# A change to a kernel

A Trainium2 kernel in raw Bass. Each change is traced through the code before it is run; then its result is given, and at the end why.

## The inputs

From the reference program:

~~~python
D_MODEL = 1024
BATCH = 1
SEQ = 1024
DEPTH = 1
DEC_BATCH = 8
DEC_SEQ = 8
PAST_LEN = 4096
PAGE_SIZE = 128
HG_HEADS = 4
HG_DIM = 128
HG_WIDTH = HG_HEADS * HG_DIM
HG_CHUNK = 64
LB_FLOOR = 1e-30
S5_GROUP = 16
S5_GROUPS = 32
S5_WIDTH = S5_GROUP * S5_GROUPS
S5_STATE = 64
NSA_HEADS = 8
NSA_KV = 2
NSA_REP = NSA_HEADS // NSA_KV
HEAD_DIM = 64
NSA_WIDTH = NSA_HEADS * HEAD_DIM
CMP_LEN = 32
CMP_STRIDE = 16
CMP_HIDDEN = 128
SEL_BLOCK = 64
SEL_TOPN = 16
SEL_QBLK = 64
WINDOW = 512
WIN_QBLK = 128
N_BUCKETS = 32
MAX_DIST = 128
N_BRANCH = 3
BR_WIDTH = 512
D_FF = -(-8 * D_MODEL // (3 * 256)) * 256
KV_W = NSA_KV * HEAD_DIM
IN_SPLITS = (HG_WIDTH, HG_WIDTH, HG_WIDTH, HG_WIDTH, S5_WIDTH, NSA_WIDTH, KV_W, KV_W, KV_W, KV_W, KV_W, KV_W, 3 * NSA_HEADS, D_MODEL, D_MODEL, D_MODEL)
N_IN = sum(IN_SPLITS)
IN_OFFSETS = tuple(sum(IN_SPLITS[:i + 1]) for i in range(len(IN_SPLITS) - 1))
NEG = -1e30
FORCE = 1e9
F32 = jnp.float32
~~~

The reference program's inputs, by name, type and shape:

~~~text
x_prompt: float32 [1, 1024, 1024]
x_sample: float32 [8, 8, 1024]
cache_nsa_kv: float32 [1, 320, 128, 4, 2, 64]
cache_win_kv: float32 [1, 8, 512, 2, 2, 64]
state_hgrn: float32 [1, 8, 4, 128, 128]
state_s5_re: float32 [1, 8, 32, 64]
state_s5_im: float32 [1, 8, 32, 64]
page_table: int32 [8, 32]
norm_mix: float32 [1, 1024]
w_in: float32 [1, 1024, 6936]
hg_lb_logits: float32 [1, 512]
hg_out_norm: float32 [1, 128]
s5_a_re: float32 [1, 32, 64]
s5_a_im: float32 [1, 32, 64]
s5_log_dt: float32 [1, 32]
s5_b_re: float32 [1, 32, 64, 16]
s5_b_im: float32 [1, 32, 64, 16]
s5_c_re: float32 [1, 32, 16, 64]
s5_c_im: float32 [1, 32, 16, 64]
s5_d: float32 [1, 512]
s5_w_glu: float32 [1, 512, 512]
nsa_qk_norm: float32 [1, 4, 64]
cmp_pe: float32 [1, 2, 32, 64]
cmp_w1: float32 [1, 2, 2048, 128]
cmp_w2: float32 [1, 2, 128, 64]
rel_bias: float32 [32, 8]
w_branch: float32 [1, 3, 512, 1024]
w_out: float32 [1, 1024, 1024]
norm_ffn: float32 [1, 1024]
w_gate_up: float32 [1, 1024, 5632]
w_down: float32 [1, 2816, 1024]
~~~

## The kernel

This version passes the check below. Parts that the changes do not touch are left out, as marked.

~~~python
import concourse.bass as bass
from concourse import mybir
from contextlib import ExitStack, contextmanager
import numpy as np
F32 = mybir.dt.float32
I32 = mybir.dt.int32
ACT = mybir.ActivationFunctionType
ALU = mybir.AluOpType
AX = mybir.AxisListType
P = 128
BANK = 512
D = 1024
KD = D // P
TP = 1024
SB, ST = 8, 8
T = TP + SB * ST
PAST = 4096
# ... lines 18 to 20 left out
HD = 64
NH, NG, NR = 8, 2, 4
# ... lines 23 to 25 left out
NTOK = 2328
TOK_CHUNK = NTOK // 6
C_SU, C_HI, C_NQ, C_KV, C_NGATE = 0, 512, 1024, 1536, 2304
R_HQ, R_HF, R_HG, R_GATES = 0, 512, 1024, 1536
NQKV = 512 + 768
STRIP = 2048
STRIP_AT = 1023
SKEW = STRIP + NH * ST
N_BUCKETS, MAX_DIST, WINDOW = 32, 128, 512
CMP_HID, CMP_STRIDE, CMP_LEN = 128, 16, 32
# ... lines 36 to 44 left out
R32 = mybir.dt.float32r
# ... lines 46 to 49 left out
    pe.matmul(out, w_lo, x_hi, start=first, stop=False)
    pe.matmul(out, w_hi, x_lo, start=False, stop=False)
    return pe.matmul(out, w_hi, x_hi, start=False, stop=last)
class GateWeights:
    def __init__(self, nc, ctx, new_sem):
        self.last_feat = new_sem("last_feat")
        self.token_hi = ctx.enter_context(nc.sbuf_tensor("wt_hi", [P, 2, KD, TOK_CHUNK], R32))
        at = nc.sbuf_base - 4 * 2 * KD * TOK_CHUNK
        shape, n = [P, 2, KD, P], 4 * 2 * KD * P
        assert 2 * n <= 4 * 2 * KD * TOK_CHUNK
        self.w = nc.alloc_sbuf_tensor_at("gw", shape, F32, offset=at)
        self.lo = nc.alloc_sbuf_tensor_at("gw_lo", shape, R32, offset=at)
        self.hi = nc.alloc_sbuf_tensor_at("gw_hi", shape, R32, offset=at + n)
# ... lines 63 to 73 left out
def project_stage(nc, gates, w_gates, x_t, g_mix, x, x_lo, x_hi, w_feat, w_tok, feat_out, tok_out, a_re, a_im, log_dt, b_in, c_in, d_in, h0_in, ident_in, s5_rows, h_prompt, h_sample):
# ... lines 75 to 80 left out
    with ExitStack() as ctx:
        new_sem = ctx.enter_context(stage_semaphores(nc))
        sb = lambda name, shape: ctx.enter_context(nc.sbuf_tensor("np_" + name, shape, F32))
        sb_r = lambda name, shape: ctx.enter_context(nc.sbuf_tensor("np_" + name, shape, R32))
        sem = lambda name, ahead=0: new_sem("np_" + name, ahead)
        rstd = sb("rstd", [P, T])
        sq = sb("sq", [P, 2, T])
# ... lines 88 to 109 left out
        ident = sb("ident", [P, P])
        h_end_p = sb("h_end_p", [P, 2, NPR, 1])
        h_end_s = sb("h_end_s", [P, 2, NPR, SB])
        ps = ctx.enter_context(nc.psum_tensor("np_ps", [P, 8, BANK], F32))
# ... lines 114 to 124 left out
        x_in, gain_in, ones_set, squared, sq_used = [sem(f"x_in{k}") for k in range(KD)], sem("gain_in"), sem("ones_set"), sem("squared"), sem("sq_used")
# ... lines 126 to 135 left out
        S = {n: sem("s_" + n) for n in
             ("par_in tab_in rows_in grouped u_tr u_copied step_set exp_in exp_done sin_in sin_done w_set wt_tr wt_copied ca_set k_mm k_copied toep_zero toep_in "
              "x_mm x_copied h_set y_mm y_sum gelu y_tr y_copied stored h_stored").split()}
        NF = w_feat.shape[0]
        NT = w_tok.shape[0]
# ... lines 141 to 152 left out
        def _(sp):
# ... lines 154 to 162 left out
            def load_rows(q):
                stored = NTL * (1 if (q + 1) * QW <= TOK_CHUNK else 2)
                for r in range(RING):
                    sp.wait_ge(t_out[r], 16 * len(range(r, stored, RING)))
                if q >= 1:
                    sp.wait_ge(S["grouped"], 2 * q)
                cols = slice(q * QW, (q + 1) * QW)
                sp.dma_start(rows_in, tok_out[0:TP, cols].rearrange("(c s) n -> c s n", s=SC)).then_inc(S["rows_in"], 16)
                sp.dma_start(small_rows, tok_out[TP:T, cols].rearrange("(c s) n -> c s n", s=SC)).then_inc(S["rows_in"], 16)
# ... lines 172 to 698 left out
ENG = mybir.EngineType
def page_ids(nc, table, at, n, engine, n_pages):
    _, ids = nc.values_load_multi_w_load_instructions(table[0:1, at:at + n], engines=(engine,), min_val=0, max_val=n_pages - 1,
                                                      skip_runtime_bounds_check_because="every transfer checks its own address")
    return ids
class CompressWeights:
    TOP = 229344 - 4 * (2 * 16 * CMP_HID + 2 * 16)
    def __init__(self, nc, new_sem):
        def at(name, shape, offset, dt=F32):
            return nc.alloc_sbuf_tensor_at("cw_" + name, shape, dt, offset=offset)
        n = 4 * 2 * 16 * CMP_HID
        self.w1 = at("w1", [P, 2, 16, CMP_HID], self.TOP)
        self.w1_lo = at("w1_lo", [P, 2, 16, CMP_HID], self.TOP, R32)
        self.pe_cols = at("pe_cols", [P, 2, 16], self.TOP + n)
        self.loaded = new_sem("cw_loaded")
# ... lines 714 to 719 stand in the diff
        R2, NB = 2 * NH * ST, PAST // CMP_STRIDE - 1
        self.table = sb("table", [1, SB * PAST // P], I32)
        self.ident = sb("ident", [P, P])
        self.rep = sb("rep", [R2, R2])
        self.pick = sb("pick", [R2, NH])
        self.gates_in = sb("gates_in", [R2, SB // 2, 3 * NH])
        self.q_diag = sb("q_diag", [P, SB, NH * ST])
        self.new_k = sb("new_k", [P, 2, SB * ST])
        self.near = sb("near", [R2, 264])
        self.win_bias = sb("win_bias", [R2, WINDOW + ST])
        self.cmp_bias = sb("cmp_bias", [R2, NB])
# ... lines 731 to 737 stand in the diff
    NCHK = PAST // CMP_STRIDE
    NPG = PAST // P
    PU = TP // 256
    PCHK = TP // CMP_STRIDE
    RAW = NCHK + 2
    NB = NCHK - 1
# ... lines 744 to 752 left out
    units = [NU if b < SB else PU for b, s in steps]
    groups = [n // 2 for n in units]
    before = [sum(groups[:k]) for k in range(NST + 1)]
# ... lines 756 to 769 left out
    nth = {what: n for n, what in enumerate(turns)}
    with ExitStack() as ctx:
# ... lines 772 to 808 stand in the diff
        rows_in, rows_stored = [sem(f"rows_in{n}") for n in range(3)], [sem(f"rows_stored{n}") for n in range(3)]
# ... lines 810 to 812 left out
        ctx.enter_context(nc.allow_non_contiguous_dma(reason="small strided tables, once"))
# ... lines 814 to 820 stand in the diff
            sp.wait_ge(table_in, 16)
            def load_rows(t):
                t0, tn = TILES[t]
                if t >= 3:
                    sp.wait_ge(rows_stored[t % 3], 32 * (t // 3))
                    sp.wait_ge(tr, nth[("rows", t - 3, 1)] + 1)
                sp.dma_start(rows[0:tn, t % 3].rearrange("p h d -> p (h d)"), tok[t0:t0 + tn, C_NQ:C_NQ + NQKV]).then_inc(rows_in[t % 3], 16)
            def load_gates(x):
                for h in range(2):
                    sp.dma_start(st.gates_in[h * R + x * ST:h * R + (x + 1) * ST], tok[TP:T, C_NGATE:C_NGATE + 24].rearrange("(b h q) x -> h q b x", h=2, q=ST)[h]).then_inc(tables_in, 16)
            def load_tables(h):
                sp.wait_ge(skewed_set, 32)
                at = slice(h * R, (h + 1) * R)
                def skewed_rows(w, lo, *dims):
                    return bass.AP(tensor=skewed.tensor, offset=skewed[w, R - ST + lo:R - ST + lo + 1].offset, ap=[[SKEW - 1, R], *dims])
                sp.dma_start(st.near[at], skewed_rows(0, STRIP_AT - 256, [1, 264])).then_inc(tables_in, 16)
                sp.dma_start(st.win_bias[at], skewed_rows(1, STRIP_AT - WINDOW, [1, WINDOW + ST])).then_inc(tables_in, 16)
                lo = STRIP_AT - (PAST - (CMP_LEN - 1)) + CMP_STRIDE * CMP_FAR
                sp.dma_start(st.cmp_bias[at, CMP_FAR:].unsqueeze(2), skewed_rows(0, lo, [CMP_STRIDE, NB - CMP_FAR], [1, 1])).then_inc(tables_in, 16)
            def load_queries():
                sp.wait_ge(turned_stored, 16 * NTL)
                sp.wait_ge(pad_set, 2)
                for h in range(NH):
                    g = h // NR
# ... lines 845 to 858 stand in the diff
                        load_rows(2 * b - 1)
                    if u == 14 and 2 <= b and 2 * b < NTL:
                        load_rows(2 * b)
                    if u == 8 and b == 1:
                        for dst, src in ((st.rep[:], rep_in), (st.pick[:], pick_in)):
# ... lines 864 to 870 left out
            for u in range(PU):
                sp.wait_ge(paired_set, NU * SB + u - SLOTS + 1)
                sp.dma_start(pages[:, u], tok[u * 256:(u + 1) * 256, C_KV:C_KV + 256].rearrange("(p t) c -> p t c", t=2)).then_inc(unit_in[u], 16)
# ... lines 874 to 889 left out
        def _(pool):
            pool.memset(eps[:], EPS)
            pool.memset(raw_hi[:, :, :, :, NCHK:RAW].bitcast(F32), 0.0)
            pool.memset(raw_lo[:, :, :, :, NCHK:RAW].bitcast(F32), 0.0).then_inc(pad_set, 1)
            def store_rows(t):
# ... lines 895 to 898 left out
                pool.dma_start(qkv[t0:t0 + tn, :], r).then_inc(rows_stored[t % 3], 16)
# ... lines 900 to 910 stand in the diff
                        store_rows(2 * b - 2)
                if b == 0:
# ... lines 913 to 919 stand in the diff
            for g in range(NG):
                act.dma_start(k_norm[g * HD:(g + 1) * HD], qk_norm[1:2, :].rearrange("o d -> d o")).then_inc(const_in, 16)
            act.dma_start(buckets[:], rel_ext).then_inc(hot_in[0], 16)
            for n in range(2):
                act.dma_start(hot[:, n], HOT[:, n * BANK:(n + 1) * BANK]).then_inc(hot_in[n], 16)
# ... lines 925 to 937 stand in the diff
            def square(k):
# ... lines 939 to 941 left out
                act.activation(sq[:, 0:16 * units[k]], keys_of(k), ACT.Square).then_inc(squared, 1)
            def take_root(k):
                n = 16 * units[k]
# ... lines 945 to 947 left out
                act.activation(rt[:, 0:n], ps[:, 6, NCHK:NCHK + n], ACT.Sqrt, bias=eps[:, 0:1]).then_inc(root, 1)
# ... lines 949 to 960 left out
            def skew_strips(w):
                for n in range(2):
                    act.wait_ge(strip_stored[n], 16 * (NSTRIP // 4) * (w + 1))
                rows_of = bass.AP(tensor=skewed.tensor, offset=skewed[w, R - ST:R - ST + 1].offset, ap=[[ST * (SKEW - 1), NH], [SKEW, ST], [1, STRIP]])
                act.dma_start(rows_of, strips[w].unsqueeze(1).to_broadcast([NH, ST, STRIP])).then_inc(skewed_set, 16)
# ... lines 966 to 974 stand in the diff
                if 3 <= i < NST + 3 and steps[i - 3][1] == 0:
                    square(i - 3)
                for m in range(groups[i] if i < NST else 0):
# ... lines 978 to 982 left out
                    for g in range(2):
                        last = act.activation(raw_hi[:, i % 2, g, :, 32 * m:32 * m + 32].rearrange("p j (u c) -> p u j c", u=2),
                                              ps[:, at % 4, :].rearrange("p (u g c j) -> p u g j c", u=2, g=2, c=16)[:, :, g], ACT.Copy)
# ... lines 986 to 1002 left out
            act.wait_ge(copied, 16 * (NH + 1))
# ... lines 1004 to 1010 stand in the diff
                    pe.wait_ge(taken, n - 3)
                return n % 4
            def turn(k, m):
                b, s = steps[k]
                pe.wait_ge(paired_set, NU * b + 2 * m + 2)
                x = bank_for(("unit", k, m))
                for u in range(2):
                    for g in range(2):
                        last = pe.transpose(ps[:, x, (2 * u + g) * P:(2 * u + g + 1) * P],
                                            paired[:, 2 * m + u, 2 * s + g].rearrange("p t d -> p (t d)"), ident[:])
# ... lines 1021 to 1033 left out
            def out(k):
                b, s = steps[k]
                n = 16 * units[k]
                if k == 0:
                    pe.wait_ge(const_in, N_CONST)
                pe.wait_ge(gelu_done, k + 1)
                if k >= 2:
                    pe.wait_ge(out_copied, k - 1)
                if s == 0:
                    for g in range(2):
                        last = pe.matmul(ps[g * HD:(g + 1) * HD, 6, 0:n], w2[:, 0], hid[:, 0, g, 0:n], start=True, stop=True)
                else:
                    for c in range((n + P - 1) // P):
                        w = min(P, n - c * P)
                        for g in range(2):
                            last = pe.matmul(ps[0:w, 7, (2 * c + g) * HD:(2 * c + g + 1) * HD], hid[:, 1, g, c * P:c * P + w], w2[:, 1], start=True, stop=True)
                last.then_inc(out_mm, 1)
            def variance(k):
# ... lines 1052 to 1062 stand in the diff
            for k in range(NST + 3):
                if k >= NST:
# ... lines 1065 to 1070 left out
                n = 16 * units[k]
                if k < 2:
                    pe.wait_ge(w1_split, k + 1)
                pe.wait_ge(taken, nth[("unit", k, groups[k] - 1)] + 1)
                if k >= 2:
                    pe.wait_ge(gelu_done, k - 1)
# ... lines 1077 to 1093 left out
        def _(dve):
            def copy_out(k):
# ... lines 1096 to 1098 left out
                if s == 0:
                    if k >= 2:
                        dve.wait_ge(root, k // 2)
                    dve.tensor_copy(kt_all[:, b] if b < SB else kp[:], ps[:, 6, 0:n]).then_inc(out_copied, 1)
                elif b < SB:
                    dve.tensor_copy(v_all[:, b].rearrange("p c d -> p (c d)"), ps[:, 7, 0:2 * P]).then_inc(out_copied, 1)
# ... lines 1105 to 1136 left out
            def take_rows(t):
# ... lines 1138 to 1140 left out
                for x, (h0, hn) in enumerate(((0, 4), (4, 2))):
                    at = nth[("rows", t, x)]
                    dve.wait_ge(tr, at + 1)
                    dve.tensor_copy(turned[:, h0:h0 + hn, 0:tn], ps[:, at % 4, 0:hn * P].rearrange("p (h t) -> p h t", t=P)[:, :, 0:tn]).then_inc(taken, 1)
            def take_strip(n):
                at = nth[("strip", n)]
                dve.wait_ge(tr, at + 1)
# ... lines 1148 to 1157 stand in the diff
                    at = nth[("unit", i, m)]
                    dve.wait_ge(hi_set, before[i] + m + 1)
# ... lines 1160 to 1171 left out
                    if m == min(5, n_groups - 1):
                        if i >= 2:
                            copy_out(i - 2)
# ... lines 1175 to 1180 stand in the diff
                    if i < NST + 2:
                        copy_out(i - 2)
                    if i - 4 < NST and steps[i - 4][1] == 0:
                        normalise(i - 4)
def sample_attention_stage(nc, cache, win_cache, qkv, overlap_in, st, out_t):
    NB = PAST // CMP_STRIDE - 1
    NPG = PAST // P
    NS = PAST // 64 + 1
# ... lines 1189 to 1196 left out
    with ExitStack() as ctx:
        new_sem = ctx.enter_context(stage_semaphores(nc))
        sb = lambda name, shape, dt=F32: ctx.enter_context(nc.sbuf_tensor("sa_" + name, shape, dt))
        sem = lambda name, ahead=0: new_sem("sa_" + name, ahead)
# ... lines 1201 to 1212 left out
        gates = sb("gates", [R2, NP2, 3])
# ... lines 1214 to 1220 left out
        rep, pick, ident, table = st.rep, st.pick, st.ident, st.table
        gates_in, q_diag, new_k, near, win_bias, cmp_bias, kt_all, v_all = st.gates_in, st.q_diag, st.new_k, st.near, st.win_bias, st.cmp_bias, st.cmp_kt, st.cmp_v
        overlap = sb("overlap", [P, 2, NS])
        ps = ctx.enter_context(nc.psum_tensor("sa_ps", [P, 8, BANK], F32))
# ... lines 1225 to 1228 left out
        turned, copied = sem("turned"), sem("copied")
        sc_mm, sc_taken = sem("sc_mm"), sem("sc_taken")
        cs_neg, cs_exp, cs_norm, cpt_tr, cpt_copied = (sem(n) for n in "cs_neg cs_exp cs_norm cpt_tr cpt_copied".split())
        blk_mm, blk_copied, oc_taken, rep_mm, rep_copied = (sem(n) for n in "blk_mm blk_copied oc_taken rep_mm rep_copied".split())
        ws_neg, ws_exp, ow_mm, ow_taken = (sem(n) for n in "ws_neg ws_exp ow_mm ow_taken".split())
        sel_neg, sel_exp, os_part, out_set, ot_tr, ot_copied, stored = (sem(n) for n in "sel_neg sel_exp os_part out_set ot_tr ot_copied stored".split())
        block = ctx.enter_context(nc.Block())
        ctx.enter_context(nc.allow_non_contiguous_dma(reason="small strided tables, once"))
        NT = NPG // 4 + 1
# ... lines 1238 to 1250 left out
        def _(sp):
            for p in range(NP2):
# ... lines 1253 to 1256 left out
                for n in range(NCK):
                    for h in range(2):
# ... lines 1259 to 1262 left out
                        ids = page_ids(nc, table, (2 * p + h) * NPG + 4 * n, 3, ENG.SP, cache.shape[0])
# ... lines 1264 to 1266 left out
        def _(pool):
            for p in range(NP2):
                for n in range(NCK):
                    if p >= 2:
                        pool.wait_ge(os_part, (p - 2) * NT + n + 1)
                    for h in range(2):
                        ids = page_ids(nc, table, (2 * p + h) * NPG + 4 * n, 4, ENG.Pool, cache.shape[0])
# ... lines 1274 to 1598 left out
class GluInputs:
    NK = 4
    TOP = 229344 - 4 * (2 * KD * T + P)
    def __init__(self, nc, new_sem):
        self.act_in = nc.alloc_sbuf_tensor_at("tr_act_in", [P, 2, KD, T], F32, offset=self.TOP)
        self.act_in_r = nc.alloc_sbuf_tensor_at("tr_act_in_r", [P, 2, KD, T], R32, offset=self.TOP)
        self.ident = nc.alloc_sbuf_tensor_at("tr_ident", [P, P], F32, offset=self.TOP + 4 * 2 * KD * T)
        flat = self.act_in[:].rearrange("p s k t -> p (s k t)")
        part = lambda k, n: flat[:, k * T:k * T + n]
        self.y = self.act_in[:, 0, self.NK:2 * self.NK]
        self.rows = part(KD, len(TILES) * 512).rearrange("p (n c) -> p n c", c=512)
        self.w = part(KD + 6, self.NK * 512).rearrange("p (k n) -> p k n", n=512)
        self.loaded = new_sem("glu_loaded")
        self.last_rows = new_sem("last_rows")
# ... lines 1613 to 1616 left out
def prompt_attention_stage(nc, ahead, ahead_in, heads_t, qkv, tok, copies, copies_w, kt_cmp, v_cmp, ident_in, out_rows):
    NT = TP // P
# ... lines 1619 to 1621 left out
    with ExitStack() as ctx:
        new_sem = ctx.enter_context(stage_semaphores(nc))
        sb = lambda name, shape: ctx.enter_context(nc.sbuf_tensor("pa_" + name, shape, F32))
# ... lines 1625 to 1629 left out
        v_all = sb("v_all", [P, 3, NT, P])
        vc = sb("vc", [NB, P])
        ident = sb("ident", [P, P])
# ... lines 1633 to 1638 left out
        gates = sb("gates", [P, NT, 3, NH])
# ... lines 1640 to 1642 left out
        ps = ctx.enter_context(nc.psum_tensor("pa_ps", [P, 8, BANK], F32))
        S = {n: new_sem("pa_" + n) for n in
             ("keys_in values_in gates_in gate_exp sel_mm win_mm sel_neg win_neg exp_done pt_tr pt_copied o_mm o_read tile_set passed anyc k_zero k_hi k_split q_hi q_split").split()}
# ... lines 1646 to 1651 left out
        def at(n):
            return n // NT, ORDER[n % NT]
# ... lines 1654 to 1770 left out
        def _(act):
# ... lines 1772 to 1795 left out
            for h in range(NH):
                for n in range(h * NT, (h + 1) * NT):
# ... lines 1798 to 1806 left out
                    act.activation(s_sel[:, n % 2, 0:hi], s_sel[:, n % 2, 0:hi], ACT.Exp, bias=c[:, 0:1], accum_out=c[:, 5:6]).then_inc(S["exp_done"], 1)
                    act.wait_ge(S["win_neg"], n + 1)
                    act.activation(s_win[:, n % 2, 0:nw], s_win[:, n % 2, 0:nw], ACT.Exp, bias=c[:, 1:2], accum_out=c[:, 6:7]).then_inc(S["exp_done"], 1)
                    act.activation(s_win[:, n % 2, 5 * P:5 * P + NB], s_win[:, n % 2, 5 * P:5 * P + NB], ACT.Exp, bias=c[:, 2:3], accum_out=c[:, 4:5]).then_inc(S["exp_done"], 1)
            copy_probs(NH * NT - 1)
        @block.vector
        def _(dve):
# ... lines 1814 to 1830 left out
            def bias_and_max(n):
# ... lines 1832 to 1836 left out
                table, far_w = tables[:, h % 2], far[:, h % 2]
# ... lines 1838 to 1881 left out
            for h in range(NH):
                for n in range(h * NT, (h + 1) * NT):
# ... lines 1884 to 1886 left out
                    if n % NT == NT // 2 + 1 and h + 1 < NH:
# ... lines 1888 to 1894 stand in the diff
    LEVELS = 7
    OWN = 3
    NEED = 8
    with ExitStack() as ctx:
        new_sem = ctx.enter_context(stage_semaphores(nc))
        sb = lambda name, shape: ctx.enter_context(nc.sbuf_tensor("hg_" + name, shape, F32))
# ... lines 1901 to 1922 left out
        ident = sb("ident", [P, P])
        own = sb("own", [SB * ST, SB])
        ones = sb("ones", [P, P])
        ps = ctx.enter_context(nc.psum_tensor("hg_ps", [P, 8, BANK], F32))
# ... lines 1927 to 1929 left out
        CHUNKS = 3 * KD // NHG
        gw_in, g_out = [new_sem("hg_gw_in0"), new_sem("hg_gw_in1", 16)], [new_sem("hg_g_out0"), new_sem("hg_g_out1")]
        gw_split, g_mm, g_copied = new_sem("hg_gw_split", 1), new_sem("hg_g_mm", 6), new_sem("hg_g_copied", 3)
        g_free = new_sem("hg_g_free", 2)
        assert nc.sbuf_base <= ahead_weights.TOP
        S = {n: new_sem("hg_" + n, 1 if n in ahead else 0) for n in
# ... lines 1936 to 1947 left out
        def _(sp):
            for dst, src in ((lb[:, 0], lb_logits), (gain[:], out_gain), (ident[:], ident_in)):
                sp.dma_start(dst, src).then_inc(S["const_in"], 16)
            sp.dma_start(masks[:], masks_in).then_inc(S["stored"], 16)
            sp.dma_start(own[:], own_in).then_inc(S["state_stored"], 16)
            def load_gate_weights(h, m):
                sp.wait_ge(g_mm, h * (3 * CHUNKS) + (3 * (m + 1)))
                sp.sem_inc(S["passed"], 1)
                sp.dma_start(gw[:, m % 2], w_gates[h * CHUNKS + m]).then_inc(gw_in[m % 2], 16)
            sp.wait_ge(gates.last_feat, 32)
            def head(h, more):
                sp.wait_ge(S["raw_used"], h * 3 + 1)
                sp.sem_inc(S["passed"], 1)
                for n, row in enumerate((R_HQ, R_HF, R_HG)):
                    sp.dma_start(raw[:, n], feat[bass.ds(h * P + row, P), :]).then_inc(S["raw_in"], 16)
# ... lines 1963 to 1966 left out
                sp.dma_start(v[:, 0:NTL], tok[0:TP, bass.ds(h * P + C_HI, P)].rearrange("(n p) c -> p n c", p=P)).then_inc(S["v_in"], 16)
                sp.dma_start(v[0:SB * ST, NTL], tok[TP:T, bass.ds(h * P + C_HI, P)]).then_inc(S["v_in"], 16)
                sp.wait_ge(S["s_new_set"], h + 1)
                sp.sem_inc(S["passed"], 1)
                sp.dma_start(state0[:], state_in[:, bass.ds(h, 1)].rearrange("b o d v -> (o d) b v")).then_inc(S["state_in"], 16)
                if not more:
                    ahead_weights.load(sp, *ahead_in)
                for m in range(2, CHUNKS + more):
                    load_gate_weights(h, m)
# ... lines 1976 to 1981 stand in the diff
        def _(pool):
            pool.memset(ones[:], 1.0).then_inc(S["ones_set"], 1)
            def split_weights(h, m):
                s = m % 2
                pool.wait_ge(gw_in[s], h * (16 * CHUNKS // 2) + 16 * (m // 2 + s))
                pool.sem_inc(S["passed"], 1)
                pool.tensor_copy(gw_hi[:, s], gw[:, s])
                pool.drain()
                pool.tensor_tensor(gw_lo[:, s], gw[:, s], gw_hi[:, s], ALU.subtract).then_inc(gw_split, 1)
            def head(h, more):
                for m in range(CHUNKS):
                    s = m % 2
                    if m + 1 < CHUNKS + more:
# ... lines 1995 to 2000 stand in the diff
                head(h, 1)
            head(NHG - 1, 0)
        @block.scalar
        def _(act):
            act.wait_ge(S["lb_sub"], 1)
            act.activation(lb[:, 1], lb[:, 1], ACT.Exp).then_inc(S["lb_exp"], 1)
            def copy_gates(h, first, last):
                for m, c in (divmod(n, 3) for n in range(first, last)):
                    s, (a, z) = m % 2, THIRDS[c]
                    if c == 0:
                        act.wait_ge(g_free, h * CHUNKS + (m + 1))
                    act.wait_ge(g_mm, h * (3 * CHUNKS) + (3 * m + c + 7))
                    act.activation(g_stage[:, s, a:z], ps[:, 5 + c, 0:z - a], ACT.Copy).then_inc(g_copied, 1)
# ... lines 2014 to 2019 left out
            def head(h, more):
# ... lines 2021 to 2025 left out
                for n in range(3):
                    act.wait_ge(S["tr"], h * 3 + (n + 1))
                    if n < 2:
                        act.activation(k_rows[:, 4 * n:4 * n + 4].rearrange("p a d -> p (a d)"), ps[:, n, :], ACT.Copy).then_inc(S["rows_copied"], 1)
                    else:
                        act.activation(k_rows[0:SB * ST, NTL], ps[0:SB * ST, 2, 0:P], ACT.Copy).then_inc(S["rows_copied"], 1)
# ... lines 2032 to 2035 left out
                if more:
                    copy_gates(h, LAST, LAST + 1)
                act.wait_ge(S["var_set"], h + 1)
# ... lines 2039 to 2052 stand in the diff
                head(h, True)
            head(NHG - 1, False)
        @block.tensor
        def _(pe):
            def gate_pieces(h, first, last):
                for m, c in (divmod(n, 3) for n in range(first, last)):
                    s, (a, z) = m % 2, THIRDS[c]
                    if c == 0:
                        pe.wait_ge(gw_split, h * CHUNKS + (m + 1))
                    pe.wait_ge(g_copied, h * (3 * CHUNKS) + (3 * m + c + 1))
# ... lines 2063 to 2065 left out
            def head(h, more):
                gate_pieces(h, 0, AT_START)
                pe.wait_ge(S["const_in"], 48)
# ... lines 2069 to 2102 left out
                pe.wait_ge(S["state_in"], h * 16 + 16)
# ... lines 2104 to 2113 left out
                if more:
                    gate_pieces(h, 3 * CHUNKS - 1, 3 * CHUNKS)
                pe.wait_ge(S["sq_done"], h * 3 + 3)
                pe.wait_ge(S["o_copied"], h + 2)
                for n, (a, z) in enumerate(COLS):
                    last = pe.matmul(ps[:, (3, 4, 2)[n], 0:z - a], ones[:], rstd[:, a:z], start=True, stop=True)
# ... lines 2120 to 2125 stand in the diff
        @block.vector
        def _(dve):
            dve.wait_ge(S["const_in"], 48)
# ... lines 2129 to 2162 left out
            with dve.Fori(0, NHG) as h:
# ... lines 2164 to 2170 left out
                dve.drain().then_inc(S["raw_used"], 3)
                dve.tensor_tensor(q_pre[:], q[:], f[:], ALU.mult)
                dve.drain().then_inc(S["level_set"], 1)
                for n in range(LEVELS):
# ... lines 2175 to 2178 left out
                    shape = [P, m >> (n + 1), 2 ** n]
# ... lines 2180 to 2195 left out
                dve.tensor_tensor(v_own[:], v[0:SB * ST, NTL:NTL + 1].to_broadcast([SB * ST, SB, P]), own[:].unsqueeze(2).to_broadcast([SB * ST, SB, P]), ALU.mult).then_inc(S["v_own_set"], 1)
                dve.wait_ge(S["u_mm"], h + 1)
                dve.wait_ge(S["state_in"], h * 16 + 16)
# ... lines 2199 to 2226 left out
def trunk_stage(nc, glu, x_t, feat, a_t, c_rows, c_t, w_branch, w_out, w_gu, w_down, g_ffn, x1_t, y_t):
    with ExitStack() as ctx:
        new_sem = ctx.enter_context(stage_semaphores(nc))
        sb = lambda name, shape, dt=F32: ctx.enter_context(nc.sbuf_tensor("tr_" + name, shape, dt))
        sem = lambda name, ahead=0: new_sem("tr_" + name, ahead)
        act_in, act_in_r, ident, NK = glu.act_in, glu.act_in_r, glu.ident, glu.NK
# ... lines 2233 to 2237 left out
        ps = ctx.enter_context(nc.psum_tensor("tr_ps", [P, 8, BANK], F32))
# ... lines 2239 to 2248 left out
        ssq, sq = wide[:, 21], wide[:, 22:24]
# ... lines 2250 to 2263 left out
        const_in, rows_in, c_in, br_in = sem("const_in"), sem("rows_in"), sem("c_in"), sem("a_in")
# ... lines 2265 to 2355 left out
        def _(pe):
# ... lines 2357 to 2414 left out
            for h in range(2):
# ... lines 2416 to 2420 left out
                first = 0
                if h == 0:
# ... lines 2423 to 2433 left out
                    first = 1
# ... lines 2435 to 2540 left out
        def _(dve):
# ... lines 2542 to 2631 left out
            dve.wait_ge(const_in, 16)
# ... lines 2633 to 2693 left out
def build_program(nc, i, o):
    def scratch(name, *shape):
        return nc.dram_tensor(name, shape, F32, kind="Internal").ap()
    feat = scratch("proj_feat", R_GATES + 3 * D, T)
    tok = scratch("proj_tok", T, NTOK)
# ... lines 2699 to 2704 left out
    cmp_kt = scratch("cmp_kt", P, TP // CMP_STRIDE - 1)
    cmp_v = scratch("cmp_v", TP // CMP_STRIDE - 1, P)
    attn_rows = scratch("attn_rows", TP, 512)
    hgrn_t = scratch("hgrn_t", 512, T)
# ... lines 2709 to 2726 stand in the diff
    with stage_semaphores(nc) as new_sem:
        glu = GluInputs(nc, new_sem)
        prompt_attention_stage(nc, glu, (s5_rows, i["s5_w_glu"], i["ident"]), heads_t, qkv, tok, copies, copies_w, cmp_kt, cmp_v, i["ident"], attn_rows)
        trunk_stage(nc, glu, i["x_t"], feat, hgrn_t, attn_rows, sample_t, i["w_branch"], i["w_out"], i["w_gate_up"], i["w_down"], i["g_ffn"], x1_t, o["y_t"])
# ... lines 2731 to 2736 left out
def shape_constants():
    f4 = np.float32
    dist = STRIP_AT - np.arange(STRIP)
    onehot = np.zeros((N_BUCKETS + 1, 2, STRIP), f4)
    for w in range(2):
        bad = (dist < 0) | ((dist >= WINDOW) if w else False)
        onehot[rel_buckets(dist), w, np.arange(STRIP)] = 1
        onehot[:, w, bad] = 0
        onehot[N_BUCKETS, w, bad] = NEG
# ... lines 2746 to 2751 left out
    levels = np.zeros((P, 7, P // 2), f4)
# ... lines 2753 to 2781 left out
    at = np.cumsum([0] + widths)
# ... lines 2783 to 2835 left out
~~~

## The check

Each version is built for the chip and then run in the instruction-level simulator with its race detector on. The run must end, and the outputs must be finite and agree with the reference within bounds. A version can fail by a data race, a semaphore race, a deadlock, NaN or inf, wrong values, a read of memory that it has not written, or a refusal by the build. The simulator fills memory that was never written with NaN and refuses most reads of bytes that still belong to an earlier tile.

## Change 1, to the kernel above

~~~diff
--- before.py
+++ after.py
@@ -714,6 +714,27 @@
     def load(self, engine, w1_in, pe_in):
         for dst, src in ((self.w1[:], w1_in), (self.pe_cols[:], pe_in)):
             engine.dma_start(dst, src).then_inc(self.loaded, 16)
+class CompressFirst:
+    PAIRED = 42080
+    W1_HI = PAIRED + 4 * PAST // 256 * 8 * HD
+    PAGES = 102528
+    SLOTS = PAST // 512
+    def __init__(self, nc, new_sem):
+        at = nc.alloc_sbuf_tensor_at
+        self.ident = at("st_ident_first", [P, P], F32, offset=17536)
+        self.paired = at("cc_paired", [P, PAST // 256, 4, 2, HD], F32, offset=self.PAIRED)
+        self.w1_hi = at("cc_w1_hi", [P, 2, 16, CMP_HID], R32, offset=self.W1_HI)
+        self.pages = at("cc_pages", [P, self.SLOTS, 2, 256], F32, offset=self.PAGES)
+        self.hid_bias = at("cc_hid_bias", [P, 2], F32, offset=self.PAGES - 32)
+        self.ids = at("cc_first_ids", [1, PAST // P], I32, offset=self.PAGES + 4 * self.SLOTS * 512)
+        self.ids_in, self.ident_read = new_sem("cc_ids_in"), new_sem("cc_ident_read")
+        self.unit_in, self.paired_set = [new_sem(f"cc_unit_in{u}") for u in range(self.SLOTS)], new_sem("cc_paired_set")
+        self.pe_done, self.w1_hi_set = new_sem("cc_pe_done"), new_sem("cc_w1_hi_set")
+    def load_unit(self, engine, cache, ids, u):
+        for j in range(2):
+            engine.dma_start(self.pages[64 * j:64 * j + 64, u % self.SLOTS], cache[ids[j]].rearrange("(p t) c -> p t c", t=2)[:, :, 0:256]).then_inc(self.unit_in[u % self.SLOTS], 16)
+    def pair(self, pool, u):
+        return pool.tensor_copy(self.paired[:, u], self.pages[:, u % self.SLOTS].rearrange("p t (s d) -> p s t d", d=HD)).then_inc(self.paired_set, 1)
 class SampleTables:
     def __init__(self, nc, ctx):
         sb = lambda name, shape, dt=F32: ctx.enter_context(nc.sbuf_tensor("st_" + name, shape, dt))
@@ -731,7 +752,7 @@
         self.cmp_kt = sb("cmp_kt", [P, SB, PAST // CMP_STRIDE])
         self.cmp_v = sb("cmp_v", [P, SB, 2, P])
 CMP_FAR = 192
-def compress_stage(nc, cache, page_table, tok, weights, w2_in, qk_norm, mean_in, ident_in, rep_in, pick_in, rel_ext, onehot,
+def compress_stage(nc, cache, page_table, tok, weights, cc, w2_in, qk_norm, mean_in, ident_in, rep_in, pick_in, rel_ext, onehot,
                    win_cache, st, kt_out, v_out, rows_out, qkv, heads_t, strips, skewed, copies, copies_w, win_p, win_s):
     NU = PAST // 256
     SLOTS = NU // 2
@@ -772,37 +793,38 @@
         new_sem = ctx.enter_context(stage_semaphores(nc))
         sb = lambda name, shape, dt=F32: ctx.enter_context(nc.sbuf_tensor("cc_" + name, shape, dt))
         sem = lambda name: new_sem("cc_" + name)
-        pages = sb("pages", [P, SLOTS, 2, 256])
-        paired = sb("paired", [P, NU, 4, 2, HD])
+        pages, paired, w1_hi = cc.pages, cc.paired, cc.w1_hi
+        assert nc.sbuf_base == cc.PAIRED
+        sb("first", [P, NU * 8 * HD + 2 * 16 * CMP_HID])
+        hid = sb("hid", [P, 2, 2, NCHK])
+        row_sq = sb("row_sq", [P, 12, HD])
+        turned = sb("turned", [P, 6, P])
+        sq = sb("sq", [P, NCHK])
+        assert nc.sbuf_base <= cc.PAGES - 32
+        sb("pages_at", [P, (cc.PAGES - nc.sbuf_base) // 4 + SLOTS * 512])
         raw_hi = sb("raw_hi", [P, 2, 2, 8, RAW], R32)
         raw_lo = sb("raw_lo", [P, 2, 2, 8, RAW], R32)
-        w1_hi = sb("w1_hi", [P, 2, 16, CMP_HID], R32)
         w2 = sb("w2", [P, 2, HD])
-        hid_bias = sb("hid_bias", [P, 2])
-        hid = sb("hid", [P, 2, 2, NCHK])
         k_norm = sb("k_norm", [P, 1])
         mean = sb("mean", [P, P])
         eps = sb("eps", [P, 1])
-        sq = sb("sq", [P, NCHK])
         rt = sb("rt", [P, NCHK])
         kp = sb("kp", [P, PCHK])
         vp = sb("vp", [PCHK, P])
         rows = sb("rows", [P, 3, NHD, HD])
-        row_sq = sb("row_sq", [P, 12, HD])
         ssq = sb("ssq", [P, 12])
         rstd = sb("rstd", [P, 12])
         gain = sb("gain", [P, 4, HD])
-        turned = sb("turned", [P, 6, P])
         buckets = sb("buckets", [N_BUCKETS + 1, NH])
         hot = sb("hot", [N_BUCKETS + 1, 2, BANK])
         strip_out = sb("strip_out", [NH, 2, BANK])
         assert nc.sbuf_base <= weights.TOP
-        w1, w1_lo, pe_cols = weights.w1, weights.w1_lo, weights.pe_cols
-        ident, table, kt_all, v_all = st.ident, st.table, st.cmp_kt, st.cmp_v
+        w1, w1_lo = weights.w1, weights.w1_lo
+        ident, table, kt_all, v_all = cc.ident, st.table, st.cmp_kt, st.cmp_v
         ps = ctx.enter_context(nc.psum_tensor("cc_ps", [P, 8, BANK], F32))
-        ident_read, const_in, gain_in, table_in, pe_done, hid_bias_set = (sem(n) for n in "ident_read const_in gain_in table_in pe_done hid_bias_set".split())
-        w1_hi_set, w1_split, pad_set = sem("w1_hi_set"), sem("w1_split"), sem("pad_set")
-        unit_in, paired_set = [sem(f"unit_in{u}") for u in range(SLOTS)], sem("paired_set")
+        const_in, gain_in, table_in = (sem(n) for n in "const_in gain_in table_in".split())
+        w1_split, pad_set = sem("w1_split"), sem("pad_set")
+        unit_in, paired_set = cc.unit_in, cc.paired_set
         tr, hi_set, taken = sem("tr"), sem("hi_set"), sem("taken")
         hid_mm, gelu_done, out_mm, out_copied = sem("hid_mm"), sem("gelu_done"), sem("out_mm"), sem("out_copied")
         squared, var_mm, root, normed, stored = sem("squared"), sem("var_mm"), sem("root"), sem("normed"), sem("stored")
@@ -814,7 +836,7 @@
         block = ctx.enter_context(nc.Block())
         HOT = onehot.rearrange("b w m -> b (w m)")
         N_CONST = 16 * 4
-        first_rows = {(0, 12): 0, (1, 0): 1, (1, 6): 2}
+        first_rows = {(1, 0): 1, (1, 6): 2}
         @block.sync
         def _(sp):
             sp.dma_start(table[:], page_table).then_inc(table_in, 16)
@@ -845,14 +867,13 @@
                     sp.dma_start(st.q_diag[HD * g:HD * (g + 1), :, h * ST:(h + 1) * ST], heads_t[h * HD:(h + 1) * HD, TP:T].rearrange("d (b q) -> d b q", q=ST)).then_inc(tables_in, 16)
                 for w, row in enumerate((4 * P, 5 * P)):
                     sp.dma_start(st.new_k[:, w], heads_t[row:row + P, TP:T]).then_inc(tables_in, 16)
-            for b in range(SB):
+            load_rows(0)
+            for b in range(1, SB):
                 for u in range(NU):
                     if u % 4 == 0:
                         ids = page_ids(nc, table, b * NPG + 2 * u, 8, ENG.SP, cache.shape[0])
-                    if b or u >= SLOTS:
-                        sp.wait_ge(paired_set, NU * b + u - SLOTS + 1)
-                    for j in range(2):
-                        sp.dma_start(pages[64 * j:64 * j + 64, u % SLOTS], cache[ids[2 * (u % 4) + j]].rearrange("(p t) c -> p t c", t=2)[:, :, 0:256]).then_inc(unit_in[u % SLOTS], 16)
+                    sp.wait_ge(paired_set, NU * b + u - SLOTS + 1)
+                    cc.load_unit(sp, cache, ids[2 * (u % 4):2 * (u % 4) + 2], u)
                     if (b, u) in first_rows:
                         load_rows(first_rows[b, u])
                     if u == 10 and 2 <= b and 2 * b - 1 < NTL:
@@ -900,11 +921,11 @@
                 pool.wait_ge(taken, nth[("rows", t, 1)] + 1)
                 pool.dma_start(heads_t[:, t0:t0 + tn].rearrange("(a p) t -> p a t", p=P), turned[:, :, 0:tn]).then_inc(turned_stored, 16)
             for b in range(SB + 1):
-                for u in range(units[2 * b]):
+                for u in range(SLOTS if b == 0 else 0, units[2 * b]):
                     pool.wait_ge(unit_in[u % SLOTS], 32 * (2 * b + u // SLOTS + 1) if b < SB else 32 * 2 * SB + 16)
                     if b >= 1:
                         pool.wait_ge(tr, nth[("unit", 2 * b - 1, u // 2)] + 1)
-                    pool.tensor_copy(paired[:, u], pages[:, u % SLOTS].rearrange("p t (s d) -> p s t d", d=HD)).then_inc(paired_set, 1)
+                    cc.pair(pool, u)
                     if u == 0 and 2 <= b and 2 * b - 3 < NTL:
                         store_rows(2 * b - 3)
                     if u == NU - 1 and 1 <= b and 2 * b - 2 < NTL:
@@ -913,7 +934,6 @@
                     pool.memset(st.q_diag[:], 0.0).then_inc(pad_set, 1)
         @block.scalar
         def _(act):
-            act.dma_start(ident[:], ident_in).then_inc(ident_read, 16)
             for dst, src in ((w2[:], w2_in), (mean[:], mean_in)):
                 act.dma_start(dst, src).then_inc(const_in, 16)
             act.dma_start(gain[:], qk_norm.unsqueeze(0).to_broadcast([P, 4, HD])).then_inc(gain_in, 16)
@@ -925,13 +945,9 @@
             def gelu(k):
                 n = 16 * units[k]
                 act.wait_ge(hid_mm, k + 1)
-                if k == 0:
-                    act.wait_ge(pe_done, 1)
-                    act.activation(hid_bias[:], ps[:, 7, 0:2], ACT.Copy).then_inc(hid_bias_set, 1)
-                    act.wait_ge(hid_bias_set, 1)
                 if k >= 2:
                     act.wait_ge(out_mm, k - 1)
-                act.activation(hid[:, k % 2, :, 0:n], ps[:, 4 + k % 2, 0:2 * n].rearrange("p (g i) -> p g i", g=2), ACT.Gelu_apprx_tanh, bias=hid_bias[:, k % 2:k % 2 + 1]).then_inc(gelu_done, 1)
+                act.activation(hid[:, k % 2, :, 0:n], ps[:, 4 + k % 2, 0:2 * n].rearrange("p (g i) -> p g i", g=2), ACT.Gelu_apprx_tanh, bias=cc.hid_bias[:, k % 2:k % 2 + 1]).then_inc(gelu_done, 1)
             def keys_of(k):
                 b = steps[k][0]
                 return kt_all[:, b] if b < SB else kp[:]
@@ -966,9 +982,6 @@
             def load_hot(n):
                 act.wait_ge(tr, nth[("strip", n - 2)] + 1)
                 act.dma_start(hot[:, n % 2], HOT[:, n * BANK:(n + 1) * BANK]).then_inc(hot_in[n % 2], 16)
-            act.wait_ge(weights.loaded, 32)
-            for s in range(2):
-                act.activation(w1_hi[:, s], w1[:, s], ACT.Copy).then_inc(w1_hi_set, 1)
             for i in range(NST + 4):
                 if 2 <= i < NST + 2:
                     gelu(i - 2)
@@ -1004,7 +1017,7 @@
             act.wait_ge(skewed_set, 32)
         @block.tensor
         def _(pe):
-            pe.wait_ge(ident_read, 16)
+            pe.wait_ge(cc.ident_read, 16)
             def bank_for(what):
                 n = nth[what]
                 if n >= 4:
@@ -1052,11 +1065,6 @@
                 n = 16 * units[k]
                 pe.wait_ge(squared, k // 2 + 1)
                 pe.matmul(ps[:, 6, NCHK:NCHK + n], mean[:], sq[:, 0:n], start=True, stop=True).then_inc(var_mm, 1)
-            pe.wait_ge(weights.loaded, 32)
-            for s in range(2):
-                for j in range(16):
-                    last = pe.matmul(ps[:, 7, s:s + 1], w1[:, s, j], pe_cols[:, s, j:j + 1], start=(j == 0), stop=(j == 15))
-            last.then_inc(pe_done, 1)
             for m in range(groups[0]):
                 turn(0, m)
             pe.wait_ge(pad_set, 1)
@@ -1148,10 +1156,11 @@
                 if n >= 2:
                     dve.wait_ge(strip_stored[n % 2], 16 * (n // 2))
                 dve.tensor_copy(strip_out[:, n % 2], ps[0:NH, at % 4, :]).then_inc(taken, 1)
-            dve.wait_ge(pe_done, 1)
-            for s in range(2):
-                dve.wait_ge(w1_hi_set, s + 1)
+            def split_weights(s):
+                dve.wait_ge(cc.pe_done, s + 1)
+                dve.wait_ge(cc.w1_hi_set, s + 1)
                 dve.tensor_tensor(w1_lo[:, s], w1[:, s], w1_hi[:, s], ALU.subtract).then_inc(w1_split, 1)
+            split_weights(0)
             for i in range(NST + 5):
                 n_groups = groups[i] if i < NST else 0
                 for m in range(n_groups):
@@ -1175,6 +1184,7 @@
                         if i >= 4 and steps[i - 4][1] == 0:
                             normalise(i - 4)
                 if i == 0:
+                    split_weights(1)
                     dve.wait_ge(gain_in, 16)
                     dve.tensor_scalar(gain[:, 0], gain[:, 0], HD ** -0.5, None, ALU.mult)
                 if i >= NST:
@@ -1888,7 +1898,7 @@
                         queries_lo(h + 1)
             finish(NH * NT - 1)
 LB_FLOOR = 1e-30
-def hgrn_stage(nc, gates, ahead_weights, ahead_in, feat, tok, x_lo, x_hi, w_gates, lb_logits, out_gain, state_in, masks_in, ident_in, own_in, out_t, state_p, state_s):
+def hgrn_stage(nc, gates, ahead_weights, ahead_in, cc, cache, page_table, feat, tok, x_lo, x_hi, w_gates, lb_logits, out_gain, state_in, masks_in, ident_in, own_in, out_t, state_p, state_s):
     NHG = 4
     NTL = TP // P
     HALF = P // 2
@@ -1976,6 +1986,15 @@
             with sp.Fori(0, NHG - 1) as h:
                 head(h, 2)
             head(NHG - 1, 0)
+            sp.wait_ge(S["raw_used"], NHG * 3 + 1)
+            sp.dma_start(cc.ids[:], page_table[0:1, 0:PAST // P]).then_inc(cc.ids_in, 16)
+            sp.wait_ge(cc.ids_in, 16)
+            for u in range(2 * cc.SLOTS):
+                if u % 4 == 0:
+                    ids = page_ids(nc, cc.ids, 2 * u, 8, ENG.SP, cache.shape[0])
+                if u >= cc.SLOTS:
+                    sp.wait_ge(cc.paired_set, u - cc.SLOTS + 1)
+                cc.load_unit(sp, cache, ids[2 * (u % 4):2 * (u % 4) + 2], u)
             sp.wait_ge(S["stored"], 16 * (NHG + 1))
             sp.wait_ge(S["state_stored"], 16 * (2 * NHG + 1))
         @block.gpsimd
@@ -1995,6 +2014,10 @@
                         split_weights(h, m + 1)
                     pool.wait_ge(g_copied, h * (3 * CHUNKS) + (3 * m + 6))
                     pool.dma_start(feat[bass.ds(h * (CHUNKS * P) + (R_GATES + m * P), P), :], g_stage[:, s]).then_inc(g_out[s], 16)
+                    if not more and m == CHUNKS - 1:
+                        for u in range(cc.SLOTS):
+                            pool.wait_ge(cc.unit_in[u], 32)
+                            cc.pair(pool, u)
                     pool.wait_ge(g_out[s], h * (16 * CHUNKS // 2) + 16 * (m // 2 + 1))
                     pool.sem_inc(g_free, 1)
             with pool.Fori(0, NHG - 1) as h:
@@ -2039,14 +2062,22 @@
                 act.activation(rstd[:], rstd[:], ACT.Sqrt).then_inc(S["root"], 1)
                 if not more:
                     copy_gates(h, LAST, LAST + 1)
+                    act.dma_start(cc.ident[:], ident_in).then_inc(cc.ident_read, 16)
                 act.wait_ge(S["s_new_set"], h + 2)
                 act.dma_start(state_p[bass.ds(h, 1)].rearrange("o d v -> (o d) v"), states[:, NTL]).then_inc(S["state_stored"], 16)
                 act.dma_start(state_s[:, bass.ds(h, 1)].rearrange("b o d v -> (o d) b v"), s_new[:]).then_inc(S["state_stored"], 16)
                 if more:
                     forget_gates(h + 1)
                     copy_gates(h + 1, 0, 2)
+                else:
+                    act.wait_ge(ahead_weights.loaded, 32)
+                    for n in range(2):
+                        act.activation(cc.w1_hi[:, n], ahead_weights.w1[:, n], ACT.Copy).then_inc(cc.w1_hi_set, 1)
                 act.wait_ge(S["out_set"], h + 1)
                 act.dma_start(out_t[bass.ds(h * P, P), :], o[:]).then_inc(S["stored"], 16)
+                if not more:
+                    act.wait_ge(cc.pe_done, 2)
+                    act.activation(cc.hid_bias[:], ps[:, 7, 0:2], ACT.Copy)
             forget_gates(0)
             copy_gates(0, 0, 2)
             with act.Fori(0, NHG - 1) as h:
@@ -2120,6 +2151,12 @@
                 last.then_inc(S["ssq_mm"], 1)
                 if not more:
                     gate_pieces(h, 3 * CHUNKS - 1, 3 * CHUNKS)
+                    pe.wait_ge(g_copied, 3 * CHUNKS * NHG + 3)
+                    pe.wait_ge(ahead_weights.loaded, 32)
+                    for n in range(2):
+                        for j in range(16):
+                            last = pe.matmul(ps[:, 7, n:n + 1], ahead_weights.w1[:, n, j], ahead_weights.pe_cols[:, n, j:j + 1], start=(j == 0), stop=(j == 15))
+                        last.then_inc(cc.pe_done, 1)
             with pe.Fori(0, NHG - 1) as h:
                 head(h, True)
             head(NHG - 1, False)
@@ -2709,18 +2746,18 @@
     s5_rows = scratch("s5_rows", T, 512)
     x1_t = scratch("x1_t", D, T)
     with stage_semaphores(nc) as new_sem:
-        weights = CompressWeights(nc, new_sem)
+        weights, first = CompressWeights(nc, new_sem), CompressFirst(nc, new_sem)
         with ExitStack() as ctx:
             x, x_lo = overlaid(nc, ctx, "tokens", [P, KD, T])
             x_hi = ctx.enter_context(nc.sbuf_tensor("tokens_hi", [P, KD, T], R32))
             gates = GateWeights(nc, ctx, new_sem)
             project_stage(nc, gates, i["w_gates"], i["x_t"], i["g_mix"], x, x_lo, x_hi, i["w_feat"], i["w_tok"], feat, tok, i["s5_a_re"], i["s5_a_im"], i["s5_log_dt"], i["s5_b"], i["s5_c"], i["s5_d"],
                           i["s5_h0"], i["ident"], s5_rows, o["s5_p"], o["s5_s"])
-            hgrn_stage(nc, gates, weights, (i["cmp_w1"], i["cmp_pe"]), feat, tok, x_lo, x_hi, i["w_gates"], i["lb_logits"], i["hg_gain"], i["hg_state"], i["levels"], i["ident"], i["own"],
+            hgrn_stage(nc, gates, weights, (i["cmp_w1"], i["cmp_pe"]), first, i["cache"], i["page_table"], feat, tok, x_lo, x_hi, i["w_gates"], i["lb_logits"], i["hg_gain"], i["hg_state"], i["levels"], i["ident"], i["own"],
                        hgrn_t, o["hg_p"], o["hg_s"])
         with ExitStack() as ctx:
             st = SampleTables(nc, ctx)
-            compress_stage(nc, i["cache"], i["page_table"], tok, weights, i["cmp_w2"], i["qk_norm"], i["head_mean"], i["ident"],
+            compress_stage(nc, i["cache"], i["page_table"], tok, weights, first, i["cmp_w2"], i["qk_norm"], i["head_mean"], i["ident"],
                            i["rep"], i["head_pick"], i["rel_ext"], i["onehot"], i["win_cache"], st, cmp_kt, cmp_v,
                            o["kv_rows"], qkv, heads_t, strips, skewed, copies, copies_w, o["win_p"], o["win_s"])
             sample_attention_stage(nc, i["cache"], i["win_cache"], qkv, i["overlap"], st, sample_t)
~~~

### Trace

Step 1, the hunks in diff order.
- CompressFirst: fixed-address ident, paired, w1_hi, pages, hid_bias, ids; 13 outer-scope semaphores; helpers load_unit and pair.
- compress_stage: signature; filler tensors "first" and "pages_at"; hid, row_sq, turned, sq moved ahead of raw_hi; local semaphores dropped.
- first_rows loses (0,12); SP calls load_rows(0) first and its unit loop starts at b=1.
- Pool starts b=0 at u=8 and calls cc.pair.
- ACT loses the ident DMA, the hid_bias copy and the w1_hi copies; PE waits cc.ident_read and loses the pe_cols matmuls (bank 7).
- DVE splits half 0 before the loop and half 1 at the end of i=0.
- hgrn: SP loads ids and 16 units, Pool pairs 8, ACT loads ident and writes w1_hi and hid_bias, PE does the pe_cols matmuls.
- build_program passes `first`.

Step 2, addresses in compress. PAIRED 42080 + 4·16·8·64 = 32768 gives W1_HI 74848; w1_hi is 16384 bytes and ends at 91232. "first" is 8192+4096 floats = 49152 bytes, also ending at 91232. hid 4096 → 95328, row_sq 3072 → 98400, turned 3072 → 101472, sq 1024 → 102496 = PAGES−32, so the `<=` assert holds. pages_at is 8+4096 floats, ending at 118912. ids occupies 118912..119040, which becomes the head of raw_hi.

Step 3, does `assert nc.sbuf_base == cc.PAIRED` hold, and is st.ident at 17536? SampleTables sums: 1024 table, 512 ident, 512 rep, 32 pick, 384 gates_in, 2048 q_diag, 512 new_k, 1056 near, 2080 win_bias, 1020 cmp_bias, 8192, 8192. Rounding 1020 to 1024 gives 25568; 42080−25568 = 16512. 16512+1024 = 17536, exactly cc.ident's offset. Both constants agree on one base, so sample attention reads the loaded bytes through st.ident. Total growth in compress is about zero: hid_bias's padded 32 bytes leave and the 32-byte gap enters.

Step 4, the same bytes during hgrn. tokens: 4·8·1088 = 34816, 16512..51328. tokens_hi: ..86144. wt_hi: 24832 bytes, ..110976. gw/gw_lo 86144..94336, gw_hi 94336..102528, which equals PAGES. Hence ident lies in x_lo, paired in x_lo/x_hi, w1_hi in x_hi and gw, hid_bias in the last bytes of gw_hi, and pages in the unused wt_hi tail plus 7936 bytes of hgrn's own first tensors, with ids after them.

Step 5, pages over hgrn tensors. SP does `sp.wait_ge(S["raw_used"], NHG * 3 + 1)`, 13. Head h reloads raw at 3h+1 (1, 4, 7, 10) and DVE adds 3 per trip, 1+12 = 13 after the last. That is reachable and has the same meaning as a reload permit. raw [P,3,T] would be 13056 bytes, 110976..124032, enough to contain 119040 if it is allocated first. The allocation lines are left out; no printed line contradicts it.

Step 6, Pool writes paired over x_lo/x_hi. Before it, at h=3, m=5: `pool.wait_ge(g_copied, ...)` = 54+21 = 75. g_copied starts at 3 and gets 72. ACT's last copy waited g_mm 54+15+2+7 = 78 = 6+72, so every PE gate matmul has finished. Ordered.

Step 7, ACT's w1_hi and ident. Both follow copy_gates(h, LAST, LAST+1) on ACT, whose g_mm wait is 78 if LAST is 17, the piece PE issues as 3·CHUNKS−1. PE consumed gw_split from Pool, which consumed the SP loads, so gw's writers are ordered too. w1_hi ends where hid starts; paired ends where w1_hi starts. w1 is read after `ahead_weights.loaded` 32. The ident DMA is issued after that wait by the ACT sequencer and PE later waits ident_read 16.

Step 8, PE on bank 7. Pieces with c=2 use bank 5+2 = 7; `pe.wait_ge(g_copied, 75)` means ACT has read the last. The two column groups run one after the other, so the second start flag clears bits of a finished group, not its data. ACT reads columns 0:2 after pe_done 2, and PE has nothing after. Could ACT and PE wait in a circle? PE needs g_copied 75 and loaded; ACT issues copy 75 before any new wait, and SP loads the weights before its unit work. ACT's out_set wait depends on DVE, which waits on none of the new semaphores. No circle.

Step 9, hid_bias write: gw_hi readers ended (pe_done 2 is later on PE, which completes in order). It has no increment, and hid_bias_set is gone; is the gelu read on ACT ordered? The Trainium skill warns that a same-engine read after write needs more than program order. Here the write is in hgrn's block and the read in compress's, with the end of a Block between them and gelu(0) also waiting hid_mm. How the Block end is implemented is not printed; semaphore and SBUF reuse between stages relies on it, for instance bank reuse by the new psum tensor. This is the thinnest ordering in the change.

Step 10, unit counts. Slots 0..7 each get two DMAs = 32; Pool waits `cc.unit_in[u], 32`, pairs, paired_set reaches 8. SP u=8 waits 1, u=15 waits 8. The second round brings unit_in to 64; compress Pool, b=0, u=8: 32·(0+1+1) = 64. SP b=1, u=0 waits 16−8+1 = 9, given by pairing u=8; its unit_in becomes 96 = 32·3. A middle trip, b=4, u=8: the wait is 64+1 = 65 and Pool's target is 32·10 = 320, matching 10 rounds. The last b=7, u=15 waits 120. The prompt's slots at 32·16+16 are unchanged. Could a slot hold two rounds in flight? The paired wait precedes each refill, so no.

Step 11, ids. `page_ids(nc, cc.ids, 2 * u, 8, ...)` at u=0,4,8,12 reads 0..31 of 32; it follows ids_in 16. raw_hi's memset comes in the next block, after SP has issued all its addresses. In-flight page DMAs cross the block end, but their bytes are covered by pages_at and the semaphores are outer-scope.

Step 12, removed waits in compress. PE's w1 reads: w1_split k+1 covers w1_lo, and through DVE's w1_hi_set also w1_hi. DVE's in-place `w1_lo` half s waits pe_done s+1 and w1_hi_set s+1; PE increments once per n, so half 0's overwrite follows its own matmuls. Half 1 at the end of i=0: DVE first needs hi_set for the eight groups of k=0, which come from PE turns issued before any w1_split 2 wait. PE k=0 needs only w1_split 1. No cycle. Bank 7 is free for out(1).

Step 13, load_rows(0) now goes first; t<3 has no waits and fills rows slot 0, a fresh tensor; hgrn's stores were waited (stored, state_stored, g_out). Rows 1 and 2 keep their places. Lines 864 to 870 are left out.

Step 14, weighing. Every new write over old bytes has a closing count: 13, 75, 78 and pe_done 2. The riskiest access is the SP page load over hgrn's first tensors, closed by raw_used 13 provided raw lies there; next is hid_bias across the block end. No fault is established, so the forecast is a pass.

Verdict before the run: it passes the check (chance of passing: 80 in 100).

### Result

The version read memory that it had not written, or went out of bounds.

~~~text
RuntimeError: Attempt to read data for sbuf tensor st_ident (id: 78) accessed memory that's potentially conflicting with
  - st_ident_first_52 (line 724, 
~~~

## Trying a fix

The message refuses a read through `st_ident` (id 78) because `st_ident_first_52` still holds its bytes; line 724 is that tensor's allocation in `CompressFirst`, and the text is cut there. The new ACT DMA in hgrn writes `cc.ident` at 17536. The compress stage reads the same handle, but `sample_attention_stage` still takes `ident` from `st.ident`, the handle that the removed compress DMA used to fill. Both span 16512 + 1024 = 17536 to 18048 per partition; equal addresses do not make them one tensor. The repair can give later readers the written handle and keep the `st_ident` reservation, on which the base 42080 rests. Rebinding once where `st` is built reaches every user. The printed uses of pages, paired, w1_hi, hid_bias and ids already go through `cc`.

~~~diff
--- before.py
+++ after.py
@@ -2758,4 +2758,5 @@
         with ExitStack() as ctx:
             st = SampleTables(nc, ctx)
+            st.ident = first.ident
             compress_stage(nc, i["cache"], i["page_table"], tok, weights, first, i["cmp_w2"], i["qk_norm"], i["head_mean"], i["ident"],
                            i["rep"], i["head_pick"], i["rel_ext"], i["onehot"], i["win_cache"], st, cmp_kt, cmp_v,
~~~

Every read of the identity after hgrn now names the tensor that the DMA wrote, and `SampleTables` still reserves its 512 bytes, so no address, count or semaphore moves. The refused read belongs to a stage after compress, which suggests the earlier accesses ran. What remains is a fault hidden behind this one, such as a race reported later. That is less likely than a pass. Chance of passing: 85 in 100.

The patched version passed the check.

The run confirms that the refused read came through the old handle. It was not run on a chip. The patch adds no instruction and moves no byte: it quiets the check and gives up nothing. "Every read of the identity after hgrn" is too wide, since `prompt_attention_stage` makes its own `ident = sb("ident", [P, P])`. The refusing stage is a guess at left-out lines. No assert ties 17536 to the reserved slot.

## Why change 1 failed

The rule comes from the check's text: most reads of bytes that still belong to one tensor are refused when they go through another, even at the same address. Before the change, `act.dma_start(ident[:], ident_in)` in `compress_stage` wrote under the handle that `sample_attention_stage` later read. The same `ident_in` values lie at the same address either way, so only the checker objects, and the repair corrects ownership rather than data.

The trace in hindsight. Step 3 went wrong. It computed the address correctly, then concluded "so sample attention reads the loaded bytes through st.ident". It took equal addresses as enough, although the stated check "refuses most reads of bytes that still belong to an earlier tile".

The printed code gave strong grounds to forecast the failure. The diff removes the only printed write to `st.ident`, and `sample_attention_stage` still unpacks it, though the lines there that use `ident` are left out. Asking who writes under that handle before its first read gives the answer "nobody".

Step 14 repeats the error: it ranks writes over old bytes and the `hid_bias` ordering and says "No fault is established", without listing reads through an old handle. The address sum of step 3 holds. The `hid_bias` lines that worried step 9 are unchanged in the patched version, which passed.

To carry over. When a load moves to an earlier stage through a fixed-address alias, list every remaining reader of the old handle. Under this checker a matching address is not enough: for most reads, writer and reader must use the same tensor.
